# A change to a kernel

A Trainium2 kernel in raw Bass. Each change is traced through the code before it is run; then its result is given, and at the end why.

## The inputs

From the reference program:

~~~python
D_MODEL = 1024
BATCH = 1
SEQ = 256
DEPTH = 2
MEM_LEN = 256
GROUP_WIDTH = D_MODEL // 2
D_MIX = 3 * GROUP_WIDTH
MOBA_HEAD_DIM = 64
MOBA_HEADS = GROUP_WIDTH // MOBA_HEAD_DIM
MOBA_BLOCK = 256
MOBA_TOPK = 3
MOBA_Q_CHUNK = 16
HGRN_HEAD_DIM = 128
HGRN_HEADS = GROUP_WIDTH // HGRN_HEAD_DIM
HGRN_CHUNK = 64
MEM_HEAD_DIM = 128
MEM_HEADS = GROUP_WIDTH // MEM_HEAD_DIM
ROPE_THETA = 500000.0
ROPE_DIM = MOBA_HEAD_DIM // 4
NORM_EPS = 1e-6
IN_COLS = 3 * GROUP_WIDTH + 3 * GROUP_WIDTH + GROUP_WIDTH + D_MIX
CHUNK = 64
RMS_EPS = 1e-6
DN_HEADS = 4
DN_DK = 128
DN_DV = 128
DN_CONV = 4
DN_QKV = 2 * DN_HEADS * DN_DK + DN_HEADS * DN_DV
DN_VAL = DN_HEADS * DN_DV
RET_HEADS = 4
RET_DK = 128
RET_DV = 128
RET_QK = RET_HEADS * RET_DK
RET_VAL = RET_HEADS * RET_DV
ROPE_BASE = 10000.0
GN_EPS = 1e-5
POOL_WINDOWS = (2, 4, 8, 16)
POOL_GROUPS = 4
POOL_GROUP = 128
POOL_WIDTH = POOL_GROUPS * POOL_GROUP
N_BRANCH = 3
D_FF = -(-8 * D_MODEL // (3 * 256)) * 256
def setup_inputs(seed=0):
    out = dict(first_inputs(seed))
    for name, value in second_inputs(seed + 1).items():
        if name != "x":
            out[name + "_2"] = value
    return out
def setup_inputs(seed=0):
    import zlib
    import numpy as np
    out = dict(_drawn_inputs(seed))
    spreads = {}
    factors = {'moba_q_norm': 8.0,
     'moba_k_norm': 8.0,
     'hgrn_o_norm': 3.495,
     'mem_norm_g': 8.0,
     'mem_q_norm': 8.0,
     'mem_k_norm': 8.0,
     'hgrn_lb_logits': 3.122,
     'dn_out_norm_2': 3.759,
     'ret_out_norm_2': 3.28}
    for name, (base, spread) in spreads.items():
        noise = np.random.default_rng([zlib.crc32(name.encode()), seed]).standard_normal(out[name].shape)
        drawn = base * np.exp(spread * noise) if base else spread * noise
        out[name] = __import__('jax').numpy.asarray(drawn.astype(out[name].dtype))
    for name, factor in factors.items():
        out[name] = (out[name] * factor).astype(out[name].dtype)
    return out
~~~

## The kernel

This version passes the check below. Parts that the changes do not touch are left out, as marked.

~~~python
import numpy as np
import concourse.bass as bass
from concourse import mybir
from contextlib import ExitStack
P = 128
S = 256
TT = S // P
D = 1024
KD = D // P
DEPTH = 2
G = D // 2
MEM = 256
# ... lines 13 to 19 left out
UNIT_K = 4
# ... lines 21 to 106 left out
GROUPS = [(f"A{l}.{g}", k) for l in range(DEPTH) for g, k in GROUPS_1] + [(f"B{l}.{g}", k) for l in range(DEPTH) for g, k in GROUPS_2]
# ... lines 108 to 124 left out
UNITS = weight_units()
# ... lines 126 to 143 left out
def first_unit(group):
    return min(u for u, (g, _, _) in enumerate(UNITS) if g == GROUP_NO[group])
def mixer_program(nc, w, out):
# ... lines 147 to 152 left out
    with ctx:
# ... lines 154 to 157 left out
        wt = sb("wt", [P, SLOTS, UNIT_K, F32_COLS])
        wt_byte = nc.sbuf_base - 4 * SLOTS * UNIT_K * F32_COLS
        ARENA = 38400
        arena = sb("arena", [P, ARENA])
# ... lines 162 to 165 left out
        hT = sb("hT", [P, TT, KD, P])
        hT_byte = nc.sbuf_base - 4 * TT * KD * P
# ... lines 168 to 170 left out
        small = sb("small", [P, 512])
# ... lines 172 to 177 left out
        w_ba = sb("w_ba", [P, DEPTH, KD, 8])
        w_ba_parts = sb("w_ba_parts", [P, DEPTH, KD, 16], FR)
# ... lines 180 to 186 left out
        def region(at, *shape):
            n = int(np.prod(shape))
            assert at + n <= ARENA
            v = arena[:, at:at + n]
            if len(shape) == 1:
                return v
            names = "abcd"[:len(shape)]
            return v.rearrange(f"p ({' '.join(names)}) -> p {' '.join(names)}",
                               **{c: s for c, s in zip(names[:-1], shape[:-1])})
        R1 = {g: 1024 * n for n, g in enumerate(["QH", "FH", "IH", "QA", "KA", "VA", "QM", "Z0", "Z1", "Z2", "KM", "VM"])}
# ... lines 197 to 201 left out
        a_memh, a_memT = take(2048), take(2048)
        a_qs, a_ks, a_B, a_qm, a_km, a_st, a_sto, a_rm = (take(1024), take(1024), take(1024), take(2048), take(2048),
                                                          take(1024), take(512), take(1024))
        a_QT, a_KT, a_S, a_PT, a_o, a_hi = take(2048), take(1024), take(3072), take(3072), take(1024), take(2048)
        assert at <= ARENA, at
        mem_hat = region(a_memh, TT, KD, P)
        mem_s = region(a_memT, TT, KD, P)
        dtmp, etmp = region(a_memT, NH, S), region(a_memT + 1024, NH, S)
        qs, ks, cum = region(a_qs, NH, S), region(a_ks, NH, S), region(a_B, NH, S)
        qmul = [region(a_qm + 1024 * i, NH, S) for i in range(2)]
        kmul = [region(a_km + 1024 * i, NH, S) for i in range(2)]
        hst, hst_off = region(a_st, TT, NH, P), region(a_sto, NH, P)
        restart = region(a_rm, 1024)
        QT, KT = region(a_QT, NH_A, S), region(a_KT, 4, S)
# ... lines 216 to 222 stand in the diff
        names_2 = ["Q", "K", "V", "DZ", "RQ", "RK", "RV", "RG", "PU", "G0", "G1", "G2", "G3", "G4", "G5"]
        R2 = {g: 1024 * n for n, g in enumerate(names_2)}
        at = 15 * 1024
# ... lines 226 to 247 left out
        def part(name, at, *shape):
            assert at + int(np.prod(shape)) <= ARENA
            return nc.alloc_sbuf_tensor_at(name, [P, *shape], FR, offset=arena_byte + 4 * at)
        wt_rest = nc.alloc_sbuf_tensor_at("wt_rest", [P, SLOTS, UNIT_K, F32_COLS], FR, offset=wt_byte)
        wt_hi = [part(f"wt_hi{i}", [b_x + 2048, b_c + 1024, b_ml, b_kt][i], UNIT_K, F32_COLS) for i in range(SLOTS)]
        mix_hi = [part(f"mix_hi{i}", [b_rst, b_gm][i], UNIT_K, F32_COLS) for i in range(MIX_HI)]
        mix_hT_hi = part("mix_hT_hi", b_tmp, TT, KD, P)
        mix_hT_rest = nc.alloc_sbuf_tensor_at("mix_hT_rest", [P, TT, KD, P], FR, offset=hT_byte)
# ... lines 256 to 262 stand in the diff
        gated_hi = [part(f"gated_hi{j}", R1[g], TT, 4, P) for j, g in enumerate(("QA", "VM", "QM"))]
        gated_rest = [part(f"gated_rest{j}", R1[f"Z{j}"], TT, 4, P) for j in range(3)]
        hT_hi, hT_rest = part("hT_hi", R2["V"], TT, KD, P), part("hT_rest", R2["RQ"], TT, KD, P)
        hid_hi, hid_rest = part("hid_hi", R2["RV"], FF_G, 2, S), part("hid_rest", R2["RV"] + FF_G * 2 * S, FF_G, 2, S)
        assert R2["RV"] + 2 * FF_G * 2 * S <= b_x + 2048 and b_kt + 2048 <= b_qd
        mres = region(R2["Q"], TT, D)
        def reg(blk, g):
            return region((R1 if blk == "A" else R2)[g], TT, F32_COLS)
# ... lines 271 to 286 left out
        def sig(name):
            if name not in named:
                named[name] = sem(name)
            return named[name]
        def computed(step):
            return step_done, STEP_NO[step] + 1
        def read_out(step):
            return step_read[STEP_NO[step] % 4], STEP_NO[step] // 4 + 1
# ... lines 295 to 304 left out
        def part_used(u, k):
            return w_used, halves_until(u - 1) + k // PART_K + 1
        def taken(group):
            return group_read[GROUP_NO[group] % 2], GROUP_NO[group] // 2 + 1
# ... lines 309 to 319 stand in the diff
            return wt_hi[i] if MIX_HI <= i < 2 * MIX_HI else mix_hi[i % MIX_HI]
        def rows_of(group, k, t):
            n = group[3:]
            if group in SPLIT_A and n in ("KM", "VM"):
                return mem_hi[:, t, k, :], mem_rest[:, t, k, :]
# ... lines 325 to 340 left out
        lbs = small[:, 460:472]
# ... lines 342 to 347 left out
        def next_units(name):
            return [first_unit(name) + i for i in range(SLOTS)]
# ... lines 350 to 352 left out
        def unit_loads(u):
            g, k0, nk = UNITS[u]
            name = GROUPS[g][0]
# ... lines 356 to 359 left out
            if name[0] == "A":
                if n in ("KM", "VM"):
                    return [piece(w["w_mem_kv"], 0 if n == "KM" else G)]
# ... lines 363 to 377 left out
        for u in range(len(UNITS)):
# ... lines 379 to 404 left out
        def _(pe):
# ... lines 406 to 438 left out
            def split_part(n, t_range, rows=None):
# ... lines 440 to 454 left out
                else:
                    for t in t_range:
                        for k in range(k1, k1 + nk):
                            kk = k0 + k
                            s_hi, s_rest = rows_of(group, kk, t)
                            for i, (a, b) in enumerate(((s_hi, hi), (s_hi, rest), (s_rest, hi))):
# ... lines 461 to 463 left out
            def split_units(group, count):
                for _ in range(count):
                    u = state["unit"]
                    g, k0, _ = UNITS[u]
                    assert GROUPS[g][0] == group
                    state["unit"] += 1
                    if k0 == k_ends(group)[0] and g >= 2:
                        pe.wait_ge(group_read[g % 2], g // 2)
                    for n in range(parts_until(u - 1), parts_until(u)):
                        split_part(n, range(TT)).then_inc(w_used, 1)
            def split_tail(count, between={}, signal=True):
                first = state["unit"]
                state["unit"] += count
                for t in range(TT):
                    for u in range(first, first + count):
                        g, k0, _ = UNITS[u]
                        if (t, u - first) in between:
                            between[t, u - first]()
                        if t == 0 and k0 == k_ends(GROUPS[g][0])[0]:
# ... lines 483 to 489 left out
            def tail(count, stationary, ahead_of, before_last):
                first = state["unit"]
                state["unit"] += count
                for t in range(TT):
                    for u in range(first, first + count):
                        g, k0, nk = UNITS[u]
# ... lines 496 to 501 left out
                        for k in range(nk):
                            if t == 1 and (u - first, k) == (count - 1, 2):
                                before_last()
                            last = nc.tensor.matmul(group_bank(GROUPS[g][0], t), stationary(k0 + k, t), wt[:, u % SLOTS, k, :],
                                                    start=(k0 + k == 0), stop=(k0 + k == GROUPS[g][1] - 1))
# ... lines 507 to 514 left out
            def tile_taken(prefix, t):
                for i in (2 * t, 2 * t + 1):
                    pe.wait_ge(*read_out(f"{prefix}{i}"))
            def rows_first(prefix, n):
                tile_taken(prefix, 0)
                split_tail(SLOTS, {(0, 3): lambda: tile_transposes(prefix, n, 1), (1, 0): lambda: tile_taken(prefix, 1)}, signal=False)
            def x_transposes(names, src, n):
                for i in range(4):
# ... lines 523 to 530 stand in the diff
            end(nc.tensor.transpose(bank("colA")[:, 0:COL_A_ROWS], small[0:COL_A_ROWS, 0:P], ident[0:COL_A_ROWS, 0:COL_A_ROWS]))
            for i in range(4):
                t, q = divmod(i, 2)
# ... lines 534 to 537 left out
            for l in range(DEPTH):
                s = lambda n: f"A{l}.{n}"
                pe.wait_ge(sig("mem_scaled"), 4 * (l + 1))
                split_units(s("KM"), 2)
                x_transposes(lambda i: s(f"xT{i}"), xs, l)
                split_units(s("VM"), 2)
                pe.wait_ge(sig("first_split"), TT * (l + 1))
                split_units(s("FH"), 2)
                for t in range(TT):
                    transposes(s(f"kmT{t}"), [reg("A", "KM")[:, t, P * j:P * j + P] for j in range(4)], (sig("km_normed"), l + 1))
                for g in ("QH", "IH"):
                    split_units(s(g), 2)
# ... lines 550 to 558 left out
                def scores(h):
                    begin(s(f"sc{h}"), read_out(s("kaT0")), read_out(s("kaT1")), read_out(s("qaT0")), read_out(s("qaT1")))
# ... lines 561 to 563 left out
                km3 = reg("A", "KM").rearrange("p t (h m) -> p t h m", h=NH)
                def mem_scores():
                    for h in range(NH):
                        begin(s(f"ms{h}"), read_out(s("kmT0")), read_out(s("kmT1")), read_out(s("qmT0")), read_out(s("qmT1")))
                        for t in range(TT):
                            last = nc.tensor.matmul(bank(s(f"ms{h}"), TT, MEM)[:, t, :].rearrange("p (a b) -> p a b", a=TT),
                                                    reg("A", "QM")[:, t, P * h:P * h + P], km3[:, :, h, :], start=True, stop=True)
                        end(last)
                def mem_transposes():
                    for h in range(NH):
                        transposes(s(f"mpt{h}"), [msc[:, h, t, P * j:P * j + P] for t in range(TT) for j in range(2)], read_out(s(f"ms{h}")))
                def mem_values():
                    for t in range(TT):
                        begin(s(f"om{t}"), *[read_out(s(f"mpt{h}")) for h in range(4)])
                        pe.wait_ge(group_read[GROUP_NO[s("VM")] % 2], GROUP_NO[s("VM")] // 2 + 1)
                        for h in range(NH):
                            for st in range(TT):
                                last = nc.tensor.matmul(bank(s(f"om{t}"))[:, P * h:P * h + P], mprT[:, h, 2 * t + st, :],
                                                        reg("A", "VM")[:, st, P * h:P * h + P], start=(st == 0), stop=(st == 1))
                        end(last)
                def hg_values():
                    for t in range(TT):
                        begin(s(f"hgo{t}"), read_out(s("hg7_0")), read_out(s("hg7_1")), read_out(s("hg8_1")))
                        pe.wait_ge(group_read[GROUP_NO[s("IH")] % 2], GROUP_NO[s("IH")] // 2 + 1)
                        for h in range(NH):
                            o = bank(s(f"hgo{t}"))[:, P * h:P * h + P]
                            if t == 1:
                                nc.tensor.matmul(o, hst_off[:, h, :], reg("A", "IH")[:, 0, P * h:P * h + P], start=True, stop=False)
                            last = nc.tensor.matmul(o, hst[:, t, h, :], reg("A", "IH")[:, t, P * h:P * h + P], start=(t == 0), stop=True)
# ... lines 593 to 597 left out
                def attn_values():
                    for t in range(TT):
                        begin(s(f"oa{t}"), *[read_out(s(f"pt{h}")) for h in range(4, 8)])
                        pe.wait_ge(group_read[GROUP_NO[s("VA")] % 2], GROUP_NO[s("VA")] // 2 + 1)
                        for h in range(8):
                            for st in range(t + 1):
                                last = nc.tensor.matmul(bank(s(f"oa{t}"))[:, DH_A * h:DH_A * (h + 1)],
                                                        prT[:, h, (t + st) * P:(t + st + 1) * P],
                                                        reg("A", "VA")[:, st, DH_A * h:DH_A * (h + 1)], start=(st == 0), stop=(st == t))
                        end(last)
                def y_transposes(j):
                    for t in range(TT):
                        transposes(s(f"yT{2 * j + t}"), [reg("A", f"Z{j}")[:, t, P * q:P * q + P] for q in range(4)], (sig("y_ready"), 3 * l + 3 - j))
                def y_taken(j):
                    for t in range(TT):
                        pe.wait_ge(*read_out(s(f"yT{2 * j + t}")))
                hg_level(0)
                for n, g in enumerate(("QM", "QM", "QA", "QA", "KA", "KA", "VA")):
                    split_units(s(g), 1)
                    hg_level(n + 1)
                hg_level(8)
                split_units(s("VA"), 1)
                for t in range(TT):
                    transposes(s(f"qmT{t}"), [reg("A", "QM")[:, t, P * j:P * j + P] for j in range(4)], (sig("qm_normed"), l + 1))
                split_units(s("Z2"), 1)
                mem_scores()
                split_units(s("Z2"), 1)
                for src, n in (("QA", "qaT"), ("KA", "kaT")):
                    for t in range(TT):
                        transposes(s(f"{n}{t}"), [reg("A", src)[:, t, P * j:P * j + P] for j in range(4)], (sig("qk_rotated"), l + 1))
                mem_transposes()
                split_units(s("Z1"), 1)
                mem_values()
                hg_values()
                split_units(s("Z1"), 1)
                for h in range(4):
                    scores(h)
                y_transposes(2)
# ... lines 636 to 643 stand in the diff
                y_taken(1)
                split_units(s("O0"), 1)
                attn_values()
                split_units(s("O1"), 1)
                y_transposes(0)
                if l + 1 < DEPTH:
                    split_units(s("O1"), 1)
                    y_taken(0)
                    split_units(s("O0"), 1)
                    split_units(s("O1"), 1)
                else:
                    split_tail(3, {(0, 1): lambda: y_taken(0), (1, 2): lambda: tile_transposes("B0.xT", DEPTH, 0)})
            for l in range(DEPTH):
# ... lines 657 to 662 left out
                for t in range(TT):
                    for k in range(KD):
                        for i, h_part in enumerate((mix_hT_hi, mix_hT_rest)):
                            last = nc.tensor.matmul(bank(s("ba"))[:, 16 * t:16 * t + 16], h_part[:, t, k, :], w_ba_parts[:, l, k, :],
                                                    start=(k == 0 and i == 0), stop=(k == KD - 1 and i == 1))
                end(last)
                split_units(s("Q"), 2)
# ... lines 670 to 678 left out
                split_units(s("K"), 2)
                split_units(s("V"), 2)
                split_units(s("RV"), 2)
                split_units(s("PU"), 1)
# ... lines 683 to 685 left out
                split_units(s("PU"), 1)
                split_units(s("RG"), 1)
# ... lines 688 to 690 left out
                split_units(s("RG"), 1)
                for n, v in (("mm", kbT), ("at", qT)):
                    for t in range(TT):
                        begin(s(f"{n}{t}"), *[read_out(s(f"{m}{t}")) for m in ("kT", "qT", "kbT")])
# ... lines 695 to 697 left out
                split_units(s("DZ"), 1)
# ... lines 699 to 756 left out
                for n in range(1, len(LEVELS)):
# ... lines 758 to 763 left out
                    else:
                        for i in range(2):
                            pe.wait_ge(*read_out(s(f"py{i}")))
# ... lines 767 to 781 left out
                for t in range(TT):
                    pe.wait_ge(*read_out(s(f"oT_r{t}")))
# ... lines 784 to 792 left out
                begin(s("do1"), read_out(s("vn1")))
# ... lines 794 to 797 left out
                split_units(s("G1"), 2)
                for t in range(TT):
                    transposes(s(f"oT_d{t}"), [reg("B", "Q")[:, t, P * q:P * q + P] for q in range(4)], (sig("dn_out"), l + 1))
                for t in range(TT):
                    pe.wait_ge(*read_out(s(f"oT_d{t}")))
                for j in range(2):
                    branch(f"BD{j}", from_dn)
                def sum_transposes(j):
# ... lines 806 to 808 left out
                    for t in range(TT):
                        pe.wait_ge(*read_out(s(f"yT{2 * j + t}")))
# ... lines 811 to 814 left out
                for j in range(BY_ROW):
                    transposes(s(f"fh{j}"), [sg[:, j, t, P * c:P * c + P] for c in range(2) for t in range(TT)], group_in(f"F{j}"))
                    split_units(s(f"F{BY_ROW}"), 1)
                for j in range(BY_ROW + 1, FF_G):
                    split_units(s(f"F{j}"), 2)
                for j in range(BY_ROW):
                    pe.wait_ge(*read_out(s(f"fh{j}")))
                for c in range(-(-KF // UNIT_K)):
                    if 2 * c >= BY_ROW:
                        pe.wait_ge(sig("hid_split"), (FF_G - BY_ROW) * l + min(2 * (c + 1), FF_G) - BY_ROW)
                    split_units(s("E0"), 1)
                split_units(s("E1"), -(-KF // UNIT_K) - SLOTS)
                split_tail(SLOTS, {(1, 3): lambda: tile_transposes(f"B{l + 1}.xT", DEPTH + 2 * l + 2, 0)} if l + 1 < DEPTH else {})
            assert state["unit"] == len(UNITS) and state["step"] == len(STEPS)
        @block.scalar
        def _(act):
# ... lines 831 to 839 left out
            def move_memory(name):
                act.wait_ge(*summed(name))
                for t in range(TT):
                    ins = nc.scalar.activation(reg("A", name[3:])[:, t], group_bank(name, t), ACT.Copy, scale=small[:, 504 + t:505 + t])
                ins.then_inc(group_read[GROUP_NO[name] % 2], 1)
            rounded = [0]
            def round_weights(count):
                while rounded[0] < count:
                    u, k, nk = PARTS[rounded[0]]
                    act.wait_ge(w_loaded[u % SLOTS], unit_value[u])
                    i = mixer_index(u)
# ... lines 851 to 857 stand in the diff
                        if i < 2 * MIX_HI:
                            act.wait_ge(w_used, halves_until(mixer[0] - 1))
                        else:
                            act.wait_ge(*part_used(mixer[i - 2 * MIX_HI if i < 3 * MIX_HI else i - MIX_HI], k))
# ... lines 862 to 877 left out
            for i in range(4):
                t, q = divmod(i, 2)
                act.wait_ge(sig("mem_gained"), i + 1)
                nc.scalar.activation(mem_hi[:, t, 4 * q:4 * q + 4, :], mem_s[:, t, 4 * q:4 * q + 4, :], ACT.Copy).then_inc(sig("mem_rounded"), 1)
            round_weights(parts_until(0))
            for t in range(TT):
                ins = nc.scalar.activation(region(R1["Z0"], TT, D)[:, t], region(a_S, TT, D)[:, t], ACT.Square, accum_out=small[:, 364 + t:365 + t])
# ... lines 885 to 891 left out
            for l in range(DEPTH):
                s = lambda n: f"A{l}.{n}"
                def round_until(i):
                    round_weights(parts_until(first_unit(s("KM")) + i))
                def evacuate(step, dst, src, scale=1.0):
                    act.wait_ge(*computed(s(step)))
                    nc.scalar.activation(dst, src, ACT.Copy, scale=scale).then_inc(step_read[STEP_NO[s(step)] % 4], 1)
                def y_rounded(j):
                    for t in range(TT):
                        act.wait_ge(*computed(s(f"yT{2 * j + t}")))
                        scale = 1.0 if j != 1 else col_b("ho_g", l)
                        nc.scalar.activation(gated_hi[j][:, t], bank(s(f"yT{2 * j + t}"), 4, P), ACT.Copy, scale=scale).then_inc(sig("y_rounded"), 1)
                def gate_sigmoid(j):
                    act.wait_ge(*taken(s(f"Z{j}")))
                    if j == 2:
                        act.wait_ge(*computed(s("ms3")))
                    else:
                        act.wait_ge(sig("z_gated"), 3 * l + 2 - j)
                    nc.scalar.activation(z_sig, reg("A", f"Z{j}"), ACT.Sigmoid).then_inc(sig("z_sig"), 1)
# ... lines 911 to 942 left out
                for t in range(TT):
                    act.wait_ge(*read_out(s(f"xT{2 * t}")))
                    act.wait_ge(*read_out(s(f"xT{2 * t + 1}")))
# ... lines 946 to 948 left out
                act.wait_ge(*taken(s("KM")))
                nc.scalar.activation(km_sq, heads(reg("A", "KM")), ACT.Square).then_inc(sig("km_squared"), 1)
# ... lines 951 to 956 left out
                round_until(6)
# ... lines 958 to 960 left out
                round_until(7)
                round_weights(parts_until(first_unit(s("KM")) + 8) - 1)
# ... lines 963 to 965 left out
                round_until(8)
                act.wait_ge(sig("mem_gain"), 1)
                for t in range(TT):
                    evacuate(f"kmT{t}", reg("A", "KM")[:, t, :], bank(s(f"kmT{t}")), small[:, 508 + l:509 + l])
                act.wait_ge(*summed(s("QH")))
                nc.scalar.activation(qs.rearrange("p (b c) s -> p b (c s)", b=2), group_banks(s("QH")), ACT.Sigmoid).then_inc(sig("hg_q_sig"), 1)
                round_until(9)
# ... lines 973 to 976 left out
                round_until(10)
                move(s("IH"))
                level_exp(1)
                round_until(11)
                for n, g in ((2, None), (3, "QM"), (4, None), (5, "QA"), (6, None), (7, "KA"), (8, None)):
                    level_exp(n)
                    round_until(10 + n)
                    if g is not None:
                        move(s(g))
                    if n == 3:
                        act.wait_ge(*taken(s("QM")))
                        nc.scalar.activation(qm_sq, heads(reg("A", "QM")), ACT.Square).then_inc(sig("qm_squared"), 1)
                    if n == 5:
                        act.wait_ge(*taken(s("QA")))
                        nc.scalar.activation(qk_sq[:, 0:1024], reg("A", "QA").rearrange("p t c -> p (t c)"), ACT.Square).then_inc(sig("qk_sq"), 1)
                move(s("VA"))
                act.wait_ge(*taken(s("KA")))
                nc.scalar.activation(qk_sq[:, 1024:2048], reg("A", "KA").rearrange("p t c -> p (t c)"), ACT.Square).then_inc(sig("qk_sq"), 1)
                for t in range(TT):
                    evacuate(f"qmT{t}", reg("A", "QM")[:, t, :], bank(s(f"qmT{t}")))
                round_until(19)
                mem_exp()
                round_until(20)
                move(s("Z2"))
                gate_sigmoid(2)
                for t in range(TT):
                    st = s(f"qaT{t}")
                    act.wait_ge(*computed(st))
# ... lines 1005 to 1010 left out
                round_until(21)
                for t in range(TT):
                    act.wait_ge(*computed(s(f"hgo{t}")))
                    nc.scalar.activation(region(a_B, TT, G)[:, t], bank(s(f"hgo{t}")), ACT.Square).then_inc(sig("ho_squared"), 1)
# ... lines 1015 to 1043 stand in the diff
                    act.wait_ge(*computed(st))
                    for k in range(4):
                        ins = nc.scalar.activation(dst[:, t, 4 * (i % 2) + k, :], bank(st, 4, P)[:, k, :], ACT.Copy,
                                                   scale=gain[:, 4 * (i % 2) + k:4 * (i % 2) + k + 1])
                    ins.then_inc(sig("h_rounded"), 1)
            for l in range(DEPTH):
# ... lines 1050 to 1069 left out
                def round_until(i):
                    round_weights(parts_until(MIX_UNITS[l][i]))
                def evacuate(step, dst, src, scale=1.0):
                    act.wait_ge(*computed(s(step)))
# ... lines 1074 to 1076 left out
                for i, g in enumerate(("RQ", "RK")):
                    round_until(4 + i)
# ... lines 1079 to 1084 left out
                round_until(6)
# ... lines 1086 to 1088 left out
                for j, g in enumerate("QKV"):
                    round_until(2 * j + 7)
# ... lines 1091 to 1097 left out
                    round_until(2 * j + 8)
# ... lines 1099 to 1104 left out
                round_until(13)
                for j, g in enumerate("QKV"):
                    for t in range(TT):
                        evacuate(f"bT{j}{t}", reg("B", g)[:, t, :], bank(s(f"bT{j}{t}")))
                    if j == 1:
                        act.wait_ge(*read_out(s("bT11")))
# ... lines 1111 to 1159 left out
                for j in range(FF_G):
                    round_weights(parts_until(last_unit(s(f"F{j}")) + AHEAD))
                    if j == BY_ROW:
                        for i in range(BY_ROW):
                            act.wait_ge(*computed(s(f"fh{i}")))
                            nc.scalar.activation(hid_hi[:, i], bank(s(f"fh{i}"), 2, S), ACT.Copy).then_inc(sig("turned"), 1)
                    if BY_ROW <= j < BY_ROW + 2:
                        act.wait_ge(*read_out(s(f"fh{j % 2}")))
# ... lines 1168 to 1179 left out
        def _(dve):
            chain = [0]
            def v(ins):
                chain[0] += 1
                ins.then_inc(v_chain, 1)
                dve.wait_ge(v_chain, chain[0])
            def evac(ins, step):
                ins.then_inc(step_read[STEP_NO[step] % 4], 1)
                dve.wait_ge(*read_out(step))
# ... lines 1189 to 1231 left out
            dve.wait_ge(*computed("colA"))
            evac(copy(cols[:, 0:COL_A_ROWS], bank("colA", COL_A_ROWS)), "colA")
            for i in range(4):
                t, q = divmod(i, 2)
                dve.wait_ge(*computed(f"memT{i}"))
# ... lines 1237 to 1250 left out
            dve.wait_ge(*computed("colB"))
# ... lines 1252 to 1256 left out
            def rotation_angles():
# ... lines 1258 to 1265 left out
                v(nc.vector.tensor_scalar(tr, tr, ROUND_MAGIC, None, ALU.subtract))
# ... lines 1267 to 1279 left out
            def normed_T(step, src_gain, dst):
                dve.wait_ge(*computed(step))
# ... lines 1282 to 1287 left out
            def h_rest(prefix, gain, t, hi, rest):
                for i in (2 * t, 2 * t + 1):
# ... lines 1290 to 1292 left out
                    for k in range(4):
                        c = 4 * (i % 2) + k
                        ins = nc.vector.scalar_tensor_tensor(rest[:, t, c, :], bank(st, 4, P)[:, k, :], gain[:, c:c + 1],
                                                             hi[:, t, c, :].bitcast(F), ALU.mult, ALU.subtract)
# ... lines 1297 to 1302 left out
                if upcoming:
                    weight_rests(parts_until(upcoming[0 if t == 0 else 3]))
                    rows_out(t)
# ... lines 1306 to 1311 stand in the diff
            for l in range(DEPTH):
                s = lambda n: f"A{l}.{n}"
                def rests_until(i):
                    weight_rests(parts_until(first_unit(s("KM")) + i))
# ... lines 1316 to 1318 left out
                if l == 0:
                    rests_until(2)
# ... lines 1321 to 1323 left out
                rests_until(2)
# ... lines 1325 to 1330 left out
                rests_until(3)
                dve.wait_ge(sig("km_squared"), l + 1)
                km = heads(reg("A", "KM"))
                v(nc.vector.tensor_reduce(small[:, 420:428], km_sq, X, ALU.add))
                asked = ask(small[:, 420:428], 8, 1.0 / P, 1e-6)
                rests_until(4)
                mul(km, km, over(given(asked), 8, P)).then_inc(sig("km_normed"), 1)
                rests_until(6)
                if l == 0:
                    zeros()
                    dd, e = small[:, 480:488], small[:, 488:496]
                    v(sub(dd[:, 0:4], col("lb", 1), col("lb", 0)))
                    v(sub(dd[:, 4:8], col("lb", 0), col("lb", 1)))
                    absolute(e, dd).then_inc(sig("lb_in"), 1)
                dve.wait_ge(*taken(s("FH")))
                absolute(dtmp, cum).then_inc(sig("hg_f_in"), 1)
                rests_until(7)
                weight_rests(parts_until(first_unit(s("KM")) + 8) - 1)
# ... lines 1349 to 1354 stand in the diff
                rests_until(8)
                if l > 0:
                    v(nc.vector.tensor_tensor(etmp, etmp, lbs[:, 0:4][:, :, None].to_broadcast([P, NH, S]), ALU.max))
                    v(mul(ks, ks, lbs[:, 8:12][:, :, None].to_broadcast([P, NH, S])))
# ... lines 1359 to 1362 left out
                rests_until(9)
# ... lines 1364 to 1401 left out
                def collect(n):
                    for t in (range(TT) if n < 8 else (1,)):
                        st = s(f"hg{n}_{t}")
                        dve.wait_ge(*computed(st))
# ... lines 1406 to 1410 left out
                def attn_scores(h0):
                    for h in range(h0, h0 + 4):
                        dve.wait_ge(*computed(s(f"sc{h}")))
# ... lines 1414 to 1427 left out
                def y_rest(j):
                    for t in range(TT):
                        st = s(f"yT{2 * j + t}")
                        dve.wait_ge(sig("y_rounded"), 6 * l + 2 * (2 - j) + t + 1)
                        if j == 1:
                            evac(nc.vector.scalar_tensor_tensor(gated_rest[j][:, t], bank(st, 4, P), col_b("ho_g", l),
                                                                gated_hi[j][:, t].bitcast(F), ALU.mult, ALU.subtract), st)
# ... lines 1435 to 1437 left out
                rests_until(10)
                products(1)
                for n in range(2, 9):
                    diff(n)
                    rests_until(9 + n)
# ... lines 1443 to 1445 left out
                qm = heads(reg("A", "QM"))
# ... lines 1447 to 1449 left out
                qk = region(R1["QA"], 32, DH_A)
# ... lines 1451 to 1455 left out
                rests_until(18)
# ... lines 1457 to 1461 left out
                for h in range(NH):
                    dve.wait_ge(*computed(s(f"ms{h}")))
# ... lines 1464 to 1466 left out
                rests_until(19)
                v(mul(qk[:, 16:32], qk[:, 16:32], over(given(asked_k), 16, DH_A)))
                v(mul(qk[:, 16:32], qk[:, 16:32], g_qk[:, l, 1][:, None, :].to_broadcast([P, 16, DH_A])))
                qkr = region(R1["QA"], 4, NH_A, DH_A)
# ... lines 1471 to 1479 left out
                rests_until(20)
                gate_by_z(2)
                rests_until(21)
                v(nc.vector.reciprocal(small[:, 408:416], small[:, 408:416]))
                for t in range(TT):
                    st = s(f"om{t}")
                    dve.wait_ge(*computed(st))
# ... lines 1487 to 1493 left out
                rests_until(22)
                r = given(asked)
                for t in range(TT):
# ... lines 1497 to 1513 stand in the diff
                    dve.wait_ge(*computed(st))
# ... lines 1515 to 1522 stand in the diff
                    return add(xt, xt, group_bank(s(f"O{j}"), t))
                if l + 1 < DEPTH:
# ... lines 1525 to 1527 left out
                    rests_until(30)
                    dve.wait_ge(*summed(s("O1")))
                    for t in range(TT):
                        add_half(t, 1).then_inc(sig("x_tile"), 1)
                    dve.wait_ge(sig("x_tile"), 2 * (l + 1))
                    nc.vector.memset(small[:, 476:477], 0.0).then_inc(group_read[GROUP_NO[s("O1")] % 2], 1)
# ... lines 1534 to 1539 stand in the diff
                        add_half(t, 0)
                        add_half(t, 1).then_inc(sig("x_tile"), 1)
                        if t == TT - 1:
                            dve.wait_ge(sig("x_tile"), 2 * (l + 1))
# ... lines 1544 to 1553 stand in the diff
                    n = GROUP_NO[s(g)]
                    return group_read[n % 2], n // 2 + 1
                def add_result(names, gain, n, upcoming=(), rows_out=None):
# ... lines 1557 to 1573 left out
                def rests_until(i):
                    weight_rests(parts_until(MIX_UNITS[l][i]))
# ... lines 1576 to 1588 left out
                rests_until(4)
                dve.wait_ge(*computed(s("ba")))
# ... lines 1591 to 1597 left out
                rests_until(5)
# ... lines 1599 to 1604 left out
                rests_until(7)
                convolve(0)
                rests_until(8)
                dve.wait_ge(*computed(s("cg")))
                v(copy(small[:, 56:64], bank(s("cg"))[:, 0:8]))
                evac(sub(small[:, 64:72], bank(s("cg"))[:, 8:16], small[:, 56:64]), s("cg"))
                dve.wait_ge(*computed(s("gb0")))
                evac(sub(decay[:, 0], bank(s("gb0"), NH, P), over(small[:, 56:60], NH, P)), s("gb0"))
                dve.wait_ge(*computed(s("gb1")))
# ... lines 1614 to 1638 left out
                dve.wait_ge(*read_out(s("bT21")))
# ... lines 1640 to 1642 left out
                dve.wait_ge(*read_out(s("gb1")))
                v(mul(ktl, kv[:, 0:4, :], over(small[:, 88:92], NH, P)))
                dve.wait_ge(*read_out(s("kbT1")))
                v(mul(kb[:, 1], kb[:, 1], over(small[:, 84:88], NH, P)))
                dve.wait_ge(*read_out(s("qT1")))
                v(mul(qd, qT[:, 1], eg))
                rests_until(16)
                for n, dst in (("mm", mT), ("at", atT)):
                    for t in range(TT):
                        dve.wait_ge(*computed(s(f"{n}{t}")))
# ... lines 1653 to 1661 left out
                for t in range(TT):
                    dve.wait_ge(*computed(s(f"mi{t}")))
                    evac(sub(inv[:, t], ident[:, None, :].to_broadcast([P, NH, P]), bank(s(f"mi{t}"), NH, P)), s(f"mi{t}"))
                for n in range(len(LEVELS)):
                    if n < 6:
                        rests_until(17 + 2 * n)
                    if 0 < n < len(LEVELS) - 1:
                        for t in range(TT):
                            st = s(f"Z{n}_{t}")
                            dve.wait_ge(*computed(st))
                            evac(sub(inv[:, t], inv[:, t], bank(st, NH, P)), st)
                    for t in range(TT if n > 0 else 0):
                        st = s(f"W{n}_{t}")
                        dve.wait_ge(*computed(st))
# ... lines 1676 to 1699 left out
                    if n == 2:
                        for i, dst in enumerate((rst[:, 0], rst[:, 1], rst_late[:, :, :])):
                            dve.wait_ge(*computed(s(f"rs{i}")))
                            evac(mul(dst, bank(s(f"rs{i}"), NH, P), decay_c[:, i % 2]), s(f"rs{i}"))
                    if n == 4:
                        ro = heads(reg("B", "RQ"))
                        dve.wait_ge(*read_out(s("ro0")))
                        dve.wait_ge(*read_out(s("ro1")))
# ... lines 1708 to 1712 left out
                    if n == 5:
# ... lines 1714 to 1717 left out
                        for i in range(2):
                            dve.wait_ge(*computed(s(f"py{i}")))
# ... lines 1720 to 1727 left out
                for t in range(TT):
                    dve.wait_ge(*computed(s(f"oT_r{t}")))
# ... lines 1730 to 1750 left out
                for t in range(TT):
                    dve.wait_ge(*read_out(s(f"do{t}")))
                head_norm(od, 8, P, None, 1.0 / P, 1e-6, sq2[:, 0:1024].rearrange("p (n d) -> p n d", n=8))
                mul(reg("B", "Q"), reg("B", "Q"), reg("B", "DZ")).then_inc(sig("dn_out"), 1)
                for t in range(TT):
                    dve.wait_ge(*computed(s(f"oT_d{t}")))
# ... lines 1757 to 1808 left out
~~~

## The check

Each version is built for the chip and then run in the instruction-level simulator with its race detector on. The run must end, and the outputs must be finite and agree with the reference within bounds. A version can fail by a data race, a semaphore race, a deadlock, NaN or inf, wrong values, a read of memory that it has not written, or a refusal by the build. The simulator fills memory that was never written with NaN and refuses most reads of bytes that still belong to an earlier tile.

## Change 1, to the kernel above

~~~diff
--- before.py
+++ after.py
@@ -216,7 +216,7 @@
         sco, prT = region(a_S, NH_A, 384), region(a_PT, NH_A, 384)
         msc, mprT = region(a_S, NH, TT, MEM), region(a_PT, NH, 4, P)
         xs = region(a_S, TT, D)
-        sq = region(a_PT, 2048)
+        sq = region(R1["KA"], 2048)
         o_tmp = region(a_o, TT, G)
         km_sq, qm_sq, z_sig = region(R1["Z0"], 8, P), region(a_S, 8, P), region(R1["KM"], TT, G)
         qk_sq = region(R1["Z0"], 2048)
@@ -256,7 +256,8 @@
         first_hi = [part("first_hi0", a_hi, UNIT_K, F32_COLS),
                     nc.alloc_sbuf_tensor_at("first_hi1", [P, UNIT_K, F32_COLS], FR, offset=const_byte + 4 * CONST_AT["cos"][0])]
         assert CONST_AT["ret_decay"][0] - CONST_AT["cos"][0] == UNIT_K * F32_COLS
-        mem_hi, mem_rest = part("mem_hi", a_qs, TT, KD, P), part("mem_rest", a_memT, TT, KD, P)
+        out_hi = [part(f"out_hi{i}", at_, UNIT_K, F32_COLS) for i, at_ in enumerate((a_qs, a_km))]
+        mem_hi, mem_rest = part("mem_hi", a_PT, TT, KD, P), part("mem_rest", a_memT, TT, KD, P)
         first_hT_hi = part("first_hT_hi", R1["QH"], TT, KD, P)
         final_hi = part("final_hi", R1["QH"], UNIT_K, F32_COLS)
         first_hT_rest = nc.alloc_sbuf_tensor_at("first_hT_rest", [P, TT, KD, P], FR, offset=hT_byte)
@@ -309,11 +310,13 @@
         def mixer_index(u):
             name = GROUPS[UNITS[u][0]][0]
             return MIX_UNITS[int(name[1])].index(u) if name in SPLIT_MIX else None
+        def first_index(u):
+            return u - first_unit(f"A{GROUPS[UNITS[u][0]][0][1]}.KM")
         def rounded_part(u):
             if u == last_unit(f"A{DEPTH - 1}.O1"):
                 return final_hi
             if GROUPS[UNITS[u][0]][0] in SPLIT_A:
-                return first_hi[u % 2]
+                return out_hi[u % 2] if first_index(u) in (24, 25, 28, 29) else first_hi[u % 2]
             i = mixer_index(u)
             if i is None:
                 return wt_hi[u % SLOTS]
@@ -523,8 +526,6 @@
                     t, q = divmod(i, 2)
                     transposes(names(i), [src[:, t, (4 * q + j) * P:(4 * q + j + 1) * P] for j in range(4)],
                                (sig("x_normed"), 2 * n + t + 1))
-                for i in range(4):
-                    pe.wait_ge(*read_out(names(i)))
             pe.wait_ge(loaded["ident"], 16)
             pe.wait_ge(loaded["rows"], 16 * 6)
             begin("colA")
@@ -636,8 +637,8 @@
                 split_units(s("Z0"), 1)
                 for h in range(4, 8):
                     scores(h)
+                split_units(s("Z0"), 1)
                 y_transposes(1)
-                split_units(s("Z0"), 1)
                 y_taken(2)
                 split_units(s("O0"), 1)
                 attn_transposes()
@@ -851,7 +852,12 @@
                     if u == last_unit(f"A{DEPTH - 1}.O1"):
                         act.wait_ge(*summed(f"A{DEPTH - 1}.Z0"))
                     elif GROUPS[UNITS[u][0]][0] in SPLIT_A:
-                        if u >= 2:
+                        n = first_index(u)
+                        if n in (24, 25):
+                            act.wait_ge(*computed(f"A{GROUPS[UNITS[u][0]][0][1]}.hg8_1"))
+                        elif n > 25 or (u > n and n < 2):
+                            act.wait_ge(*part_used(u - 4, k))
+                        elif u >= 2:
                             act.wait_ge(*part_used(u - 2, k))
                     elif i is not None and i >= MIX_HI:
                         mixer = MIX_UNITS[int(GROUPS[UNITS[u][0]][0][1])]
@@ -1015,29 +1021,29 @@
                 round_until(22)
                 move(s("Z1"))
                 gate_sigmoid(1)
+                round_until(23)
                 attn_exp(0)
                 y_rounded(2)
-                round_until(23)
+                round_until(25)
                 attn_exp(4)
                 y_rounded(1)
-                round_until(24)
                 move(s("Z0"))
                 gate_sigmoid(0)
                 for h in range(8):
                     evacuate(f"pt{h}", prT[:, h, :], bank(s(f"pt{h}"), 384))
-                round_until(25)
+                round_until(28)
                 if l + 1 < DEPTH:
+                    act.wait_ge(*computed(s("oa1")))
                     for t in range(TT):
                         act.wait_ge(sig("mem_gained"), 4 + t + 1)
                         nc.scalar.activation(mem_hi[:, t], mem_s[:, t], ACT.Copy).then_inc(sig("mem_rounded"), 1)
-                round_until(27)
                 y_rounded(0)
+                round_until(29 if l + 1 == DEPTH else 31)
                 if l == 0:
                     act.wait_ge(sig("lb_in"), 1)
                     a(nc.scalar.activation(small[:, 496:504], small[:, 488:496], ACT.Exp, scale=-1.0))
                     nc.scalar.activation(small[:, 496:504], small[:, 496:504], ACT.Ln, bias=1.0).then_inc(sig("lb_ln"), 1)
                     nc.scalar.activation(lbs[:, 8:12], small[:, 484:488], ACT.Sigmoid).then_inc(sig("lb_sig"), 1)
-                round_until(29 if l + 1 == DEPTH else 31)
             def h_round(prefix, gain, t, dst):
                 for i in (2 * t, 2 * t + 1):
                     st = f"{prefix}{i}"
@@ -1306,6 +1312,7 @@
             def scale_memory(l):
                 for t in range(TT):
                     mul(mem_s[:, t], mem_hat[:, t], col("mem_norm_g", l)[:, :, None].to_broadcast([P, KD, P])).then_inc(sig("mem_gained"), 1)
+            def memory_rests():
                 for t in range(TT):
                     dve.wait_ge(sig("mem_rounded"), 4 + t + 1)
                     sub(mem_rest[:, t], mem_s[:, t], mem_hi[:, t].bitcast(F)).then_inc(sig("mem_scaled"), TT)
@@ -1349,6 +1356,9 @@
                 dve.wait_ge(sig("hg_ln"), l + 1)
                 v(nc.vector.scalar_tensor_tensor(etmp, cum, 0.0, dtmp, ALU.min, ALU.subtract))
                 if l > 0:
+                    dve.wait_ge(sig("lb_ln"), 1)
+                    v(nc.vector.scalar_tensor_tensor(lbs[:, 0:8], dd, 0.0, small[:, 496:504], ALU.min, ALU.subtract))
+                    dve.wait_ge(sig("lb_sig"), 1)
                     v(add(etmp, etmp, lbs[:, 4:8][:, :, None].to_broadcast([P, NH, S])))
                     v(sub(dtmp, etmp, lbs[:, 0:4][:, :, None].to_broadcast([P, NH, S])))
                     absolute(dtmp, dtmp).then_inc(sig("hg_lb_in"), 1)
@@ -1497,17 +1507,17 @@
                     st = s(f"hgo{t}")
                     evac(mul(o_tmp[:, t].rearrange("p (h d) -> p h d", h=NH), bank(st, NH, P), over(r[:, 4 * t:4 * t + 4], NH, P)), st)
                 attn_scores(0)
+                rests_until(23)
                 gate_by_z(1)
                 gate(1, o_tmp)
                 y_rest(2)
-                rests_until(23)
                 attn_scores(4)
+                rests_until(25)
                 y_rest(1)
-                rests_until(24)
                 gate_by_z(0)
+                rests_until(27)
                 if l + 1 < DEPTH:
                     scale_memory(l + 1)
-                rests_until(25)
                 v(nc.vector.reciprocal(small[:, 384:400], small[:, 384:400]))
                 for t in range(TT):
                     st = s(f"oa{t}")
@@ -1515,8 +1525,10 @@
                     evac(mul(o_tmp[:, t].rearrange("p (h d) -> p h d", h=NH_A), bank(st, NH_A, DH_A),
                              over(small[:, 384 + 8 * t:392 + 8 * t], NH_A, DH_A)), st)
                 gate(0, o_tmp)
-                rests_until(27)
+                rests_until(28)
                 y_rest(0)
+                if l + 1 < DEPTH:
+                    memory_rests()
                 rests_until(29)
                 def add_half(t, j):
                     xt = x[:, t, G * j:G * j + G]
@@ -1534,6 +1546,7 @@
                     rests_until(31)
                     for t in range(TT):
                         norm_tile(l + 1, t, xs)
+                    v(nc.vector.memset(region(a_km, 2048), 0.0))
                 else:
                     for t in range(TT):
                         dve.wait_ge(*((sig("first_tile"), 1) if t == 0 else summed(s("O1"))))
@@ -1544,10 +1557,6 @@
                             for j in range(2):
                                 nc.vector.memset(small[:, 476 + j:477 + j], 0.0).then_inc(group_read[j], 1)
                         next_rows(t, DEPTH, next_units("B0.RQ"), lambda t: h_rest("B0.xT", col("mix_pre", 0), t, mix_hT_hi, mix_hT_rest))
-                if l == 0:
-                    dve.wait_ge(sig("lb_ln"), 1)
-                    v(nc.vector.scalar_tensor_tensor(lbs[:, 0:8], dd, 0.0, small[:, 496:504], ALU.min, ALU.subtract))
-                    dve.wait_ge(sig("lb_sig"), 1)
             for l in range(DEPTH):
                 s = lambda n: f"B{l}.{n}"
                 def group_in(g):
~~~

### Trace

**Step 1. Hunks in order.**
- `sq` moves from `a_PT` to `R1["KA"]`, 2048 floats (KA and VA, 4096 to 6144).
- New `out_hi` at `a_qs` and `a_km`. `mem_hi` moves from `a_qs` to `a_PT`.
- `first_index`; units 24, 25, 28, 29 round into `out_hi[u % 2]`.
- `x_transposes` loses four `read_out` waits on the tensor queue.
- The second `Z0` unit goes before `y_transposes(1)`.
- New waits in `round_weights`.
- Scalar order changes: rounding goes to 23, 25, 28, 31 (29 in the last layer), and a wait on `oa1` guards `mem_hi`.
- `scale_memory` is split; `memory_rests` comes after `y_rest(0)`.
- The `lbs` computation moves into layer 1.
- Vector rests move; `memset(region(a_km, 2048))` is added at the end of layer 0.

**Step 2. Sizes.** One `out_hi` is 4 × 512 = 2048 floats. `a_qs` and `a_ks` are consecutive takes of 1024, so `out_hi[0]` ends where `a_B` begins. `a_km` is one take of 2048. `mem_hi` is 2 × 8 × 128 = 2048 inside the 3072 of `a_PT`. All fit, and no arena space is added.

**Step 3. Who held each rounded buffer before?** The printed tensor order gives KM 0,1 up to Z0 22,23, then O0 24, O0 25, O1 26, O1 27, O0 28, O1 29: 30 units a layer, so parity holds in layer 1.
- Unit 22 is in `first_hi[0]`, 23 in `first_hi[1]`.
- Units 24 and 25 go to `out_hi[0]` and `[1]`, after `computed("hg8_1")`.
- 26 goes to `first_hi[0]`, last held by 22, which is u − 4. 27 follows 23, 28 follows 24, 29 follows 25.
- Units 30 and 31 (n = 0, 1, and `u > n`) wait for 26 and 27, the last holders. Unit 32 waits for 30.
- Unit 0 waits for nothing. Unit 59 is `final_hi`, taken by the first branch.

`part_used(u - 4, k)` names the last holder each time.

**Step 4. Is `a_qs`/`a_km` dead at `hg8_1`?** `kmul` is read by the tensor engine in the levels; level 8 is the last and has only t = 1. The skill page on TensorE has matmuls complete in program order, so `hg8_1` covers the earlier levels. The products that read `qs` and `ks` feed that level. `hg_values` reads `hst`, `hst_off` and IH only. Nothing printed reads these bytes later in the layer.

**Step 5. Does layer 1 still find zeros in `kmul`?** Units 25 and 29 now overwrite `a_km`. The added `memset` clears all 2048 floats. It follows `dve.wait_ge(*summed(s("O1")))`, so unit 29 has been read by then, and `v` chains it. Where these zeros are first set is left out. `qs` is rewritten in layer 1 after `summed(QH)`; the writer of `ks` is left out.

**Step 6. `mem_hi` over `prT`.** For layer 1 the scalar engine writes it after `act.wait_ge(*computed(s("oa1")))`. `attn_values` is the last reader of `prT`, and `oa1` is its last step. The next write over it is the evacuation of layer 1's `mpt` steps, which the tensor engine issues after the KM and VM units that read `mem_hi`. `mem_scaled` still reaches 4 per layer (two increments of `TT`). Closed.

**Step 7. `sq` over KA and VA.** At the end of layer 0 the vector engine's adds into `x` follow `summed(O1)`, so by then the transposes of KA and the `attn_values` read of VA are over. `gated_hi[0]` at QA takes 2 × 4 × 128 = 1024 floats and ends at 4096, where `sq` begins; `gated_hi[2]` at QM begins at 6144. At the start KA and VA are filled only after projections that depend on the normed x. The uses of `sq` are left out. If the second program used it, it would meet `hT_rest` at `R2["RQ"]` = 4096; no printed line does, and the printed one there uses `sq2`.

**Step 8. The removed `read_out` waits.** Which hazard did they cover? FH, the first group after them that takes the normed rows, still waits `first_split` at `TT * (l + 1)`; the VM units read `mem_hi` and `mem_rest`. Bank reuse by `kmT0` comes after FH, so behind `first_split`; the scalar engine keeps its own `read_out` waits for all four xT steps. The counters are still raised in order.

**Step 9. Can the new order lock?** Layer 0, from scores 0 to 3:
- Scalar rounds 22 and 23 (needs 20 and 21 used, which precede). Vector does `attn_scores(0)`, then rests to 23. `attn_exp(0)` and `y_rounded(2)` need scores and yT4/yT5, issued before unit 22.
- Scalar rounds 24, 25: `hg8_1` is past, and slots 0, 1 were freed by 20, 21. Vector does `y_rest(2)`, which frees the yT banks for the later scores, then `attn_scores(4)`, rests to 25, and `y_rest(1)`.
- Tensor: 22, scores 4 to 7, 23, `y_transposes(1)` (`y_ready` at 3l + 2 from `gate(1)`, already issued), 24, transposes, 25.
- Scalar moves Z0 after 23, evacuates pt0 to pt7, then rounds to 28: units 22, 23, 24 are used by then. Vector waits at rests 27, needing only that.
- `oa1` needs the pt evacuations, and `mem_gained` comes from `scale_memory`, before vector's wait on oa. `y_rounded(0)` needs unit 26 and `gate(0)`; both are reachable.
- `memory_rests` needs `mem_rounded`, issued before `y_rounded(0)`. Then 29 (25 used), 30 (26), 31 (27).

No cycle appears. In the last layer, 28 needs only 24, and the tail's units 27, 28, 29 sit in three different buffers.

**Step 10. Moved `lbs`.** `dd` is bound in the l = 0 pass and stays bound. Its columns 480:488 and the scalar result 496:504 are overwritten by no printed line in between. `lb_ln` and `lb_sig` are waited on before `lbs[:, 4:8]`, `lbs[:, 0:4]` and `lbs[:, 8:12]` are read, and `v` orders the write of `lbs[:, 0:8]`. Scalar reaches its part at the end of layer 0 without needing layer 1. Closed.

**Step 11. Tail of layer 1 against the second program's rounding.** Unit 60 (slot 0, freed by 56) may be rounded into `mix_hi[0]` at `b_rst` while unit 58 is still read from `out_hi[0]` at `a_qs`. Is that an overlap? `wt_hi` for mixer units 2 and 3 waits `halves_until(mixer[0] - 1)`, so only `b_rst` and `b_gm` matter. The offsets are left out. The second program's takes begin at 15 × 1024, and `R2["RV"] + 2 * FF_G * 2 * S <= b_x + 2048` suggests that `b_x` lies first, about where `a_qs` falls, with `b_rst` elsewhere. `mix_hT_hi` is written after transposes placed at (1, 2), after unit 58's last read. Not proved, but nothing printed shows a collision.

**Step 12. Weighing.** No printed line gives a fault: each reused buffer has a wait on its last holder, and the zeros are restored. The riskiest access is unit 25's write over `kmul`, closed by the wait on `hg8_1` and the `memset` after `summed(O1)`. What remains is a possible race in the unseen placement of `mix_hi` or uses of `sq`. The forecast is a pass.

Verdict before the run: it passes the check (chance of passing: 77 in 100).

### Result

The version passed the check. It also gave the right result on a Trainium2 chip.

## Why change 1 passed

A near version read memory that it had not written, or went out of bounds:

~~~text
RuntimeError: Attempt to read data for sbuf tensor arena (id: 7) accessed memory that's potentially conflicting with
  - out_hi1_61 (line 250, 
~~~

From that version to this one:

~~~diff
--- before.py
+++ after.py
@@ -217,5 +217,5 @@
         msc, mprT = region(a_S, NH, TT, MEM), region(a_PT, NH, 4, P)
         xs = region(a_S, TT, D)
-        sq = region(a_PT, 2048)
+        sq = region(R1["KA"], 2048)
         o_tmp = region(a_o, TT, G)
         km_sq, qm_sq, z_sig = region(R1["Z0"], 8, P), region(a_S, 8, P), region(R1["KM"], TT, G)
@@ -257,6 +257,6 @@
                     nc.alloc_sbuf_tensor_at("first_hi1", [P, UNIT_K, F32_COLS], FR, offset=const_byte + 4 * CONST_AT["cos"][0])]
         assert CONST_AT["ret_decay"][0] - CONST_AT["cos"][0] == UNIT_K * F32_COLS
-        out_hi = [part(f"out_hi{i}", at_, UNIT_K, F32_COLS) for i, at_ in enumerate((a_qm, a_km))]
-        mem_hi, mem_rest = part("mem_hi", a_qs, TT, KD, P), part("mem_rest", a_memT, TT, KD, P)
+        out_hi = [part(f"out_hi{i}", at_, UNIT_K, F32_COLS) for i, at_ in enumerate((a_qs, a_km))]
+        mem_hi, mem_rest = part("mem_hi", a_PT, TT, KD, P), part("mem_rest", a_memT, TT, KD, P)
         first_hT_hi = part("first_hT_hi", R1["QH"], TT, KD, P)
         final_hi = part("final_hi", R1["QH"], UNIT_K, F32_COLS)
@@ -1034,4 +1034,5 @@
                 round_until(28)
                 if l + 1 < DEPTH:
+                    act.wait_ge(*computed(s("oa1")))
                     for t in range(TT):
                         act.wait_ge(sig("mem_gained"), 4 + t + 1)
@@ -1546,4 +1547,5 @@
                     for t in range(TT):
                         norm_tile(l + 1, t, xs)
+                    v(nc.vector.memset(region(a_km, 2048), 0.0))
                 else:
                     for t in range(TT):
~~~

The change rounds weight units 25 and 29 into `out_hi[1]` at `a_km`, which is also `kmul`. Its zeros are set only once, before layer 0, so layer 1 would meet the bytes that units 25 and 29 left wherever its products do not write.

`v(nc.vector.memset(region(a_km, 2048), 0.0))` refills the whole area. It comes after `dve.wait_ge(*summed(s("O1")))`, when the tensor engine has read unit 29, the last O1 unit. The same wait covers the vector engine's own reads of that part, since the tensor engine waits for the rests before it uses the unit.

The near version also had `out_hi[1]` at `a_km` but no memset. Its message reports a read through `arena` that conflicts with `out_hi1_61`. The reader is not named; likely it is a level matmul that reads `kmul` in layer 1. The message shows the check's rule: most reads of bytes still held by a tile under another name are refused. The code gives the other half, that the zeros are set only once.

The same diff moves `out_hi[0]` from `a_qm` to `a_qs`, but the printed part of the message names only `out_hi1_61`.

The trace in hindsight. The forecast was right. Step 5 decided it: it asked whether layer 1 still finds zeros in `kmul`, and closed on the added memset after `summed(O1)`. The near version's message confirms that risk.

The recount agrees: 30 units a layer, `out_hi[0]` at 2048 floats over `a_qs` and `a_ks`, unit 29 odd and so in `out_hi[1]`, `sq` from 4096 to 6144.

Step 5 left open where the zeros in `kmul` are first set and who writes `ks`. Steps 7, 8 and 11 rested partly on left-out lines: the uses of `sq`, the bank numbers, and `b_rst`. The pass settles these doubts for the simulator, and the chip run gave the right result.

To carry over. When a buffer is laid over memory that an earlier one-time fill had set, check that the fill is repeated before the next layer's first read, and after the last reader of the new contents.
